# A change to a kernel

A Trainium2 kernel in Tile. Each change is traced through the code before it is run; then its result is given, and at the end why.

## The inputs

From the reference program:

~~~python
D_MODEL = 1024
BATCH = 1
SEQ = 512
DEPTH = 1
DEC_BATCH = 1
DEC_SEQ = 32
PAST_LEN = 256
CHUNK = 64
N_META = 16
D_FF = 2816
D_CONV = 1024
CONV_WIDTH = 3
N_HEADS = 16
QK_NOPE = 64
QK_ROPE = 32
QK_DIM = QK_NOPE + QK_ROPE
V_HEAD = 64
Q_LORA = 384
KV_LORA = 128
ROPE_THETA = 10000.0
RMS_EPS = 1e-6
Q_BLOCK = 128
NEG_INF = -1e30
COL_SIZES = (D_CONV, D_CONV, D_CONV, Q_LORA, KV_LORA, QK_ROPE, D_MODEL, D_MODEL)
D_IN_ALL = sum(COL_SIZES)
kernel_name = "hybrid_shortconv_mla_macaron_stream_step"
_drawn_inputs = setup_inputs
def setup_inputs(seed: int = 0) -> dict:
    key = jax.random.key(seed)
    ks = jax.random.split(key, 32)
    f32 = jnp.float32
    def nrm(k, shape, scale):
        return jax.random.normal(k, shape, f32) * scale
    def gain(k, dim):
        return 1.0 + 0.02 * jax.random.normal(k, (DEPTH, dim), f32)
    return {
        "x_prompt": nrm(ks[0], (BATCH, SEQ, D_MODEL), 1.0),
        "x_sample": nrm(ks[1], (DEC_BATCH, DEC_SEQ, D_MODEL), 1.0),
        "cache_conv": nrm(ks[2], (DEPTH, DEC_BATCH, CONV_WIDTH - 1, D_CONV), 1.0),
        "cache_kv_latent": nrm(ks[3], (DEPTH, DEC_BATCH, PAST_LEN, KV_LORA), 1.0),
        "cache_k_rope": nrm(ks[4], (DEPTH, DEC_BATCH, PAST_LEN, QK_ROPE), 1.0),
        "meta_tokens": nrm(ks[5], (N_META, D_MODEL), 1.0),
        "ffn1_norm": gain(ks[6], D_MODEL),
        "ffn1_w_gate": nrm(ks[7], (DEPTH, D_MODEL, D_FF), D_MODEL ** -0.5),
        "ffn1_w_up": nrm(ks[8], (DEPTH, D_MODEL, D_FF), D_MODEL ** -0.5),
        "ffn1_w_down": nrm(ks[9], (DEPTH, D_FF, D_MODEL), D_FF ** -0.5),
        "mix_norm": gain(ks[10], D_MODEL),
        "w_in_all": nrm(ks[11], (DEPTH, D_MODEL, D_IN_ALL), D_MODEL ** -0.5),
        "conv_w": nrm(ks[12], (DEPTH, CONV_WIDTH, D_CONV), CONV_WIDTH ** -0.5),
        "w_conv_out": nrm(ks[13], (DEPTH, D_CONV, D_MODEL), D_CONV ** -0.5),
        "q_a_norm": gain(ks[14], Q_LORA),
        "w_uq": nrm(ks[15], (DEPTH, Q_LORA, N_HEADS * QK_DIM), Q_LORA ** -0.5),
        "kv_a_norm": gain(ks[16], KV_LORA),
        "w_ukv": nrm(ks[17], (DEPTH, KV_LORA, N_HEADS * (QK_NOPE + V_HEAD)), KV_LORA ** -0.5),
        "q_norm": gain(ks[18], QK_DIM),
        "k_norm": gain(ks[19], QK_DIM),
        "w_mla_out": nrm(ks[20], (DEPTH, N_HEADS * V_HEAD, D_MODEL), (N_HEADS * V_HEAD) ** -0.5),
        "w_out_all": nrm(ks[21], (DEPTH, D_MODEL, D_MODEL), D_MODEL ** -0.5),
        "ffn2_norm": gain(ks[22], D_MODEL),
        "ffn2_w_gate": nrm(ks[23], (DEPTH, D_MODEL, D_FF), D_MODEL ** -0.5),
        "ffn2_w_up": nrm(ks[24], (DEPTH, D_MODEL, D_FF), D_MODEL ** -0.5),
        "ffn2_w_down": nrm(ks[25], (DEPTH, D_FF, D_MODEL), D_FF ** -0.5),
    }
def setup_inputs(seed=0):
    import zlib
    import numpy as np
    out = dict(_drawn_inputs(seed))
    spreads = {}
    factors = {'ffn1_norm': 4.803,
     'q_a_norm': 8.0,
     'kv_a_norm': 2.746,
     'q_norm': 8.0,
     'k_norm': 8.0,
     'ffn2_norm': 7.95,
     'cache_conv': 3.876}
    for name, (base, spread) in spreads.items():
        noise = np.random.default_rng([zlib.crc32(name.encode()), seed]).standard_normal(out[name].shape)
        drawn = base * np.exp(spread * noise) if base else spread * noise
        out[name] = __import__('jax').numpy.asarray(drawn.astype(out[name].dtype))
    for name, factor in factors.items():
        out[name] = (out[name] * factor).astype(out[name].dtype)
    return out
~~~

## The kernel

This version passes the check below. Parts that the changes do not touch are left out, as marked.

~~~python
from contextlib import ExitStack
from functools import partial
from itertools import chain
import numpy as np
import concourse.bacc as bacc
import concourse.bass as bass
import concourse.tile as tile
from concourse import mybir
from concourse._compat import with_exitstack
from concourse.bass_utils import run_bass_kernel_spmd
from concourse.masks import make_identity
F32 = mybir.dt.float32
F32R = mybir.dt.float32r
I32 = mybir.dt.int32
AF = mybir.ActivationFunctionType
ALU = mybir.AluOpType
AX = mybir.AxisListType
PSUM = bass.MemoryType.PSUM
DRAM = bass.MemoryType.DRAM
P = 128
D = 1024
KD = D // P
META, SAMP, SEQ, PAST = 16, 32, 512, 256
MS = META + SAMP
T = MS + SEQ
L = SAMP + SEQ
FF = 2816
NF = FF // P
HEADS, NOPE, ROPE, QK, VD = 16, 64, 32, 96, 64
HALF = ROPE // 2
QLORA, KVL = 384, 128
KQ = QLORA // P
EPS = 1e-6
CHUNK = 64
NOSYNC = mybir.DependencyInfo(mybir.DependencyClass.NoSync, mybir.DependencyReason.DATA)
NQ = SEQ // P
G = 4
NG = HEADS // G
OB, OC, OV = 0, D, 2 * D
OQ = 3 * D
OKV = OQ + QLORA
OGC = OKV + KVL + ROPE
OGM = OGC + D
KEYS = PAST + SAMP + META + SEQ
KP = PAST + SAMP
QP = 32
QW = QP + SAMP + SEQ
NEG = -1e30
WMAX = KD * P
OUT_ORDER = (0, 4, 1, 5, 2, 6, 3, 7)
class Pieces:
    def __init__(self, engine):
        self.engine = engine
    def __getattr__(self, name):
# ... lines 55 to 57 left out
        def pieces(out, a, b):
            n = out.shape[1]
            step = max(1, 256 // int(np.prod(out.shape[2:])))
            count = -(-n // step)
            cuts = [n * j // count for j in range(count + 1)]
            for lo, hi in zip(cuts, cuts[1:]):
                last = op(out[:, lo:hi], a[:, lo:hi], b[:, lo:hi])
            return last
        return pieces
@with_exitstack
def encoder_step(ctx: ExitStack, tc: tile.TileContext, i, o):
    nc = tc.nc
    V, S, PE, GP = nc.vector, nc.scalar, nc.tensor, Pieces(nc.gpsimd)
    def dma(out, in_):
        return nc.sync.dma_start(out, in_)
    def f(ap):
        return ap.bitcast(F32)
    gp = ctx.enter_context(tc.tile_pool(name="glob", bufs=1))
    wp = ctx.enter_context(tc.tile_pool(name="wts", bufs=3))
    dp = ctx.enter_context(tc.tile_pool(name="spill", bufs=1, space=DRAM))
    ident = gp.tile([P, P], F32, tag="ident", name="ident")
    make_identity(nc, ident)
    ones = gp.tile([P, 1], F32, tag="ones", name="ones")
    GP.memset(ones, 1.0)
    cT = gp.tile([P, 72], F32, tag="cT", name="cT")
    gkv = gp.tile([P, KVL], F32, tag="gkv", name="gkv")
    cs = gp.tile([P, 5, 2, HALF], F32, tag="cs", name="cs")
    xh = gp.tile([P, KD, T], F32R, tag="xh", name="xh")
    xl = gp.tile([P, KD, T], F32R, tag="xl", name="xl")
    r1 = gp.tile([P, 5], F32, tag="r1", name="r1")
    r2 = gp.tile([P, 5], F32, tag="r2", name="r2")
    r3 = gp.tile([P, 5], F32, tag="r3", name="r3")
    gqk = gp.tile([P, 2], F32, tag="gqk", name="gqk")
    y_dram = dp.tile([KD, P, T], F32, tag="y_dram", name="y_dram")
    cy_dram = dp.tile([KD, P, L], F32, tag="cy_dram", name="cy_dram")
    gt_dram = dp.tile([2 * KD, P, L], F32, tag="gt_dram", name="gt_dram")
    cb_dram = dp.tile([KD, P, L], F32, tag="cb_dram", name="cb_dram")
    at_dram = dp.tile([KD, P, L], F32, tag="at_dram", name="at_dram")
    G1, GM, G2, GQA, CW, CC = 0, 8, 16, 24, 27, 51
    def split(hi, lo, src, E=None):
        a = S.copy(hi, src)
        return a, (E or V).tensor_sub(lo, src, f(hi))
    def load(srcs, tiles=None, E=None):
        raw, hi, lo = tiles or (
            wp.tile([P, WMAX], F32, tag="wr", name="wr", bufs=2),
            wp.tile([P, WMAX], F32R, tag="wh", name="wh", bufs=3),
            wp.tile([P, WMAX], F32R, tag="wl", name="wl", bufs=3),
# ... lines 105 to 107 left out
        for src in srcs:
            k, c = src.shape[0] // P, src.shape[1]
            dma(
                raw[:, pos : pos + k * c].rearrange("p (k c) -> p k c", c=c),
                src.rearrange("(k p) c -> p k c", p=P),
            )
# ... lines 114 to 119 left out
            pos += k * c
        split(hi[:, :pos], lo[:, :pos], raw[:, :pos], E)
        return views[0] if len(views) == 1 else views
    def load_early(ws):
        tiles = [
            [wp.tile([P, WMAX], d, tag=t, name=t, bufs=b) for d, t, b in (
# ... lines 126 to 128 left out
        for k0, k1, E in ((0, KD // 2, V), (KD // 2, KD, GP)):
            for w, (raw, hi, lo) in zip(ws, tiles):
                c = slice(k0 * P, k1 * P)
                dma(
                    raw[:, c].rearrange("p (k c) -> p k c", c=P),
                    w[k0 * P : k1 * P].rearrange("(k p) c -> p k c", p=P),
                )
                split(hi[:, c], lo[:, c], raw[:, c], E)
        return [[t.rearrange("p (k c) -> p k c", c=P) for t in ts[1:]] for ts in tiles]
    def mm3(out, a, b, start, stop, onto=False):
        PE.matmul(out, a[0], b[0], start=start, stop=False, skip_group_check=onto)
        PE.matmul(out, a[0], b[1], start=False, stop=False, skip_group_check=onto)
        PE.matmul(out, a[1], b[0], start=False, stop=stop, skip_group_check=onto)
    def at_k(ops, k, cols=slice(None)):
        return ops[0][:, k, cols], ops[1][:, k, cols]
    def rsqrt(pool, out, v, tag):
        sh = list(v.shape)
        a = pool.tile(sh, F32, tag=tag + "a", name=tag + "a")
        b = pool.tile(sh, F32, tag=tag + "b", name=tag + "b")
        V.tensor_scalar(
            out.bitcast(I32), v.bitcast(I32), -0.5, 1597463007.0, op0=ALU.mult, op1=ALU.add
        )
        for _ in range(3):
            V.tensor_mul(a, out, out)
            V.scalar_tensor_tensor(b, a, -0.5, v, op0=ALU.mult, op1=ALU.mult)
            V.scalar_tensor_tensor(out, b, 1.5, out, op0=ALU.add, op1=ALU.mult)
# ... lines 155 to 167 left out
    def halves(ap, lo=0):
        return ap[:, lo:].rearrange("p (h n) -> p h n", n=(T - lo) // 2)
    def summed(pool, gain, lo, y):
        n = (T - lo) // 2
        KH = KD // 2
        xsh = pool.tile([P, KH, 4, n], F32R, tag="xsh", name="xsh")
        xsl = pool.tile([P, KH, 4, n], F32R, tag="xsl", name="xsl")
        def gates():
            return pool.tile([P, 2, 2 * n], F32, tag="tg", name="tg", bufs=3)
        def combine(k, after=None):
            z = gates()
            made = []
            for j in range(2):
                m = k + j * KH
                S.activation(z[:, j], y[:, m, lo:], AF.Identity, scale=cT[:, gain + m : gain + m + 1])
            c = gates().rearrange("p a (b n) -> p (a b) n", n=n)
            b11, b12, b21, b22 = (z[:, j // 2, (j % 2) * n : (j % 2 + 1) * n] for j in range(4))
            made.append(V.tensor_sub(c[:, 0], b11, b12))
# ... lines 186 to 193 left out
            if after:
                for x in made:
                    tc.add_manual_dep(x.ins, after.ins.name, NOSYNC, reason="later")
            return made[-1]
        return gates, (xsh, xsl), [partial(combine, k) for k in range(KH)]
    def ffn(pool, acc, one, wg, wu, wd, lo, y, R, w0, sums, before, done):
        n = (T - lo) // 2
        N2 = 2 * n
        KH = KD // 2
        HW = KH * P
        Rv = halves(R, lo)
        cols = [slice(lo + j * n, lo + (j + 1) * n) for j in range(2)]
        xs = (xh, xl)
        gates, (xsh, xsl), combine = sums
        a = {}
        def pair_tiles(p):
            if p not in a:
                a[p] = [
                    pool.tile([P, 2, N2], F32R, tag=t, name=t, bufs=3) for t in ("ah", "al")
                ]
            return a[p]
        def rows():
            return pool.tile([P, N2], F32, tag="tu", name="tu", bufs=2)
        def two(ap):
            return ap.rearrange("p (h n) -> p h n", n=n)
        def plain(p):
            ah, al = pair_tiles(p)
            w = w0 or [load([x[:, :P]]) for x in (wg, wu)]
            ps = [acc(), acc()]
            order = [(k, q) for k in OUT_ORDER for q in range(2)]
            if w0:
# ... lines 225 to 234 left out
            for x in (wg, wu):
                w = load([x[:, P : 2 * P]])
                ps.append(acc())
                for k in range(KD):
                    for q in range(2):
# ... lines 240 to 254 left out
        def moving(what):
            if what < 4:
                return lambda k: (xsh[:, k, what], xsl[:, k, what])
            k0, q = ((0, 0), (KH, 0), (KH, 1))[what - 4]
            return lambda k: at_k(xs, k0 + k, cols[q])
        X1, X2, X3, X4, B11, B21, B22 = (moving(j) for j in range(7))
        def fetch(w, p):
            c0 = 2 * p * P
            raw = [
                wp.tile([P, WMAX], F32, tag="wr", name="wr", bufs=2),
                pool.tile([P, WMAX], F32, tag="wq", name="wq", bufs=2),
            ]
            for j, t in enumerate(raw):
                c = c0 + (1 - j) * P
                dma(
                    t.rearrange("p (k c) -> p k c", c=P),
                    w[:, c : c + P].rearrange("(k p) c -> p k c", p=P),
                )
            return raw
        made_hi = []
        def operands(raw, after=None):
            def parts(*args):
                views, made = halved(*args)
                steps.extend(made)
                return views
            steps = []
            a11, a12, a21, a22 = (t[:, h * HW : (h + 1) * HW] for t in raw for h in range(2))
            sums = [pool.tile([P, 2 * HW], F32, tag="ws", name="ws", bufs=2) for _ in range(2)]
            s1, s3, s2, s4 = (t[:, h * HW : (h + 1) * HW] for t in sums for h in range(2))
            A = parts(raw[0], wp, "w", 3)
            steps.append(V.tensor_add(s1, a21, a22))
            steps.append(V.tensor_add(s3, a21, a11))
            B = parts(sums[0], pool, "y", 3)
# ... lines 288 to 291 left out
            if after:
                for j, x in enumerate(steps):
                    tc.add_manual_dep(x.ins, after[j > 1].ins.name, NOSYNC, reason="later")
            return views
        def halved(src, where, tag, bufs):
            hi, lo = (
                where.tile(list(src.shape), F32R, tag=tag + t, name=tag + t, bufs=bufs)
                for t in "hl"
            )
            made = split(hi, lo, src)
            return [
                [t[:, h * HW : (h + 1) * HW].rearrange("p (k c) -> p k c", c=P) for t in (hi, lo)]
                for h in range(src.shape[1] // HW)
            ], made
        def product(out, w, x, first=True):
            for k in range(KH):
                mm3(out, at_k(w, k), x(k), first and k == 0, k == KH - 1, not first)
        def kept(src):
            t = pool.tile([P, n], F32, tag="kept", name="kept", bufs=4)
            S.copy(t, src)
            return t
        def job(p, ops, finish, into):
# ... lines 314 to 327 left out
            u3 = pool.tile([P, n], F32, tag="kept", name="kept", bufs=4)
# ... lines 329 to 337 left out
        def plain_job(p, w, finish, into):
            out = into()
            for j in range(2):
                ops = load([w[:, (2 * p + j) * P : (2 * p + j + 1) * P]])
                ps = acc()
                for k in range(KD):
                    for q in range(2):
                        mm3(ps[:, q, :n], at_k(ops, k), at_k(xs, k, cols[q]), k == 0, k == KD - 1)
                S.copy(two(out(j)), ps[:, :, :n])
                yield
            finish()
            yield
        G = {}
        def gate_job(p, ops):
            def into():
                G[p] = gates()
                return lambda j: G[p][:, j]
            def finish():
                g = G[p]
                V.tensor_mul(g, g, R[:, None, lo:].to_broadcast([P, 2, N2]))
                S.activation(g, g, AF.Silu)
            return job(p, ops, finish, into) if ops else plain_job(p, wg, finish, into)
        def up_job(p, ops):
            u = []
            def into():
                u.extend(rows() for _ in range(2))
                return lambda j: u[j]
            def finish():
                ah, al = pair_tiles(p)
                for j in range(2):
                    V.tensor_mul(u[j], u[j], G[p][:, j])
                    split(ah[:, j], al[:, j], u[j], V if p == NF // 2 - 1 else GP)
            return job(p, ops, finish, into)
        def down(pairs, last):
            nf = 2 * len(pairs)
            r0 = 2 * pairs[0] * P
            group = {2: 4, 4: 2, 6: 1}[nf]
            ws = {}
            def weights(m):
                ws[m // group] = load([wd[r0 : r0 + nf * P, m * P : (m + group) * P]])
            def open_(m):
                if m and m % group == 0:
                    weights(m)
                return acc()
            def part(ps, m, j0, j1):
                w = ws[m // group]
                mc = slice((m % group) * P, (m % group + 1) * P)
                for j in range(j0, j1):
                    ah, al = a[pairs[j // 2]]
                    for q in range(2):
                        x = slice(q * n, (q + 1) * n)
                        mm3(
                            ps[:, q, :n], (w[0][:, j, mc], w[1][:, j, mc]),
                            (ah[:, j % 2, x], al[:, j % 2, x]), j == 0, j == nf - 1,
                        )
            def close(ps, m):
                t = two(rows())
                V.scalar_tensor_tensor(t, ps[:, :, :n], 0.5, Rv, op0=ALU.mult, op1=ALU.mult)
                V.tensor_add(halves(y[:, m], lo), halves(y[:, m], lo), t)
                if last:
                    done(m)
            weights(0)
            yield
            ahead = 2 if last else 0
            opened = []
            for m in range(ahead):
# ... lines 404 to 413 left out
            for m in range(ahead, KD):
# ... lines 415 to 417 left out
                yield
            if last:
                done(KD)
        chunks = [[0, 1], [2, 3], [4, 5], [6, 7], [8, 9, 10]]
# ... lines 422 to 430 left out
        for x, (make, w, p) in enumerate(jobs):
# ... lines 432 to 442 left out
            if x + 1 < len(jobs):
                ops = operands(raws[x + 1], combine and x == 0 and made[-2:])
                if "u3" in G:
                    tc.add_manual_dep(made_hi[0].ins, G["u3"].ins.name, NOSYNC, reason="later")
# ... lines 447 to 462 left out
    def gained(m, ysrc, gain, lo, sq, tmp):
        g = cT[:, gain + m : gain + m + 1]
        S.activation(xh[:, m, lo:], ysrc, AF.Identity, scale=g)
        V.scalar_tensor_tensor(
            xl[:, m, lo:], ysrc, g, f(xh[:, m, lo:]), op0=ALU.mult, op1=ALU.subtract
        )
        if m == 0:
            GP.tensor_mul(sq[:, lo:], ysrc, ysrc)
        else:
            GP.tensor_mul(tmp[:, lo:], ysrc, ysrc)
            GP.tensor_add(sq[:, lo:], sq[:, lo:], tmp[:, lo:])
    def token_rstd(pool, ps, sq, rstd, meta):
        ms = pool.tile([P, 5], F32, tag="ms", name="ms")
# ... lines 476 to 481 left out
        if meta:
            sqm = pool.tile([P, MS], F32, tag="sqm", name="sqm")
# ... lines 484 to 492 left out
    R1 = gp.tile([P, T], F32, tag="R", name="R1", bufs=2)
    R2 = gp.tile([P, T], F32, tag="R", name="R2", bufs=2)
    kvt = gp.tile([P, 5, KVL + ROPE], F32, tag="kvt", name="kvt")
    with ExitStack() as es:
        pool = es.enter_context(tc.tile_pool(name="ffn1", bufs=1, reuse_waits="tile"))
        y = pool.tile([P, KD, T], F32, tag="y", name="y")
        craw = pool.tile([P, P], F32, tag="craw", name="craw")
        qkr = pool.tile([2, QK], F32, tag="qkr", name="qkr")
        xp = pool.tile([P, 4, D], F32, tag="xsh", name="xp")
        xm = pool.tile([P, D], F32, tag="xsl", name="xm")
        ss = pool.tile([P, 5], F32, tag="ss", name="ss")
        ms1 = pool.tile([P, 5], F32, tag="ms", name="ms1")
        wg, wu, wd = (i[f"ffn1_w_{x}"][0] for x in ("gate", "up", "down"))
        psum1 = es.enter_context(tc.tile_pool(name="ps1", bufs=2, space=PSUM, reuse_waits="tile"))
        def acc():
            return psum1.tile([P, 2, 512], F32, tag="acc", name="acc")
        with tc.tile_pool(name="ps0", bufs=4, space=PSUM, reuse_waits="tile") as psum:
            def px():
                return psum.tile([P, 512], F32, tag="px", name="px")
            def rows(src, r, n):
                dma(craw[r : r + n], src)
# ... lines 514 to 546 left out
            for t, step in enumerate((3, 5, 8, 10, 6)):
                junk = pool.tile([P, D], F32, tag="tg", name="junk", bufs=3)
# ... lines 549 to 551 left out
                tc.add_manual_dep(x.ins, steps[step].ins.name, NOSYNC, reason="later")
            V.tensor_scalar(ms1, ss, 1.0 / D, EPS, op0=ALU.mult, op1=ALU.add)
            rsqrt(pool, r1, ms1, "nr")
        psum2 = es.enter_context(tc.tile_pool(name="ps1b", bufs=1, space=PSUM, reuse_waits="tile"))
        def one(tag):
            return psum2.tile([P, 512], F32, tag=tag, name=tag, bufs=2 if tag == "b" else 1)
        def before(step):
# ... lines 559 to 569 left out
            else:
                last = spread(one("b1"), one("b2"), r1, R1, MS, True)
                n = CC + 16
                ps = one("b")
# ... lines 574 to 577 left out
                V.tensor_copy(gqk[:QK], ps[:QK, :2])
                return last
        late = {}
        def done(m):
            if m == 0:
                late["yms"] = pool.tile([P, KD, MS], F32, tag="zh", name="yms")
                late["sq"] = pool.tile([P, T], F32, tag="xsl", name="sq")
                late["tmp"] = pool.tile([P, T], F32, tag="tg", name="sqt", bufs=3)
                late["wkv"] = pool.tile([P, KD, KVL + ROPE], F32, tag="xsh", name="wkv")
# ... lines 587 to 592 left out
            if m == KD - 2:
# ... lines 594 to 596 left out
                GP.memset(kvt[:, 4], 0.0)
        ffn(pool, acc, one, wg, wu, wd, 0, y, R1, w0, summed(pool, G1, 0, y), before, done)
        sq, wkv, yms = late["sq"], late["wkv"], late["yms"]
        for ts in ((0, 1), (2, 3), (4,)):
            ps = acc()
            for k0, k1 in ((0, KD - 1), (KD - 1, KD)):
                for t in ts:
# ... lines 604 to 610 left out
            for t in ts:
                n = P if t < 4 else MS
                S.copy(kvt[:n, t], ps[:n, t % 2, : KVL + ROPE])
        ps = acc()
        token_rstd(pool, ps[:, 0], sq, r2, True)
    es_early = ExitStack()
    early = es_early.enter_context(
        tc.tile_pool(name="early", bufs=1, side="right", reuse_waits="tile")
    )
    es_back = ctx.enter_context(ExitStack())
    with ExitStack() as es:
        pool = es.enter_context(tc.tile_pool(name="mix", bufs=1, reuse_waits="tile"))
        psum = es.enter_context(tc.tile_pool(name="ps2", bufs=2, space=PSUM, reuse_waits="tile"))
        def bank(tag):
            return psum.tile([P, 512], F32, tag=tag, name=tag)
        NL = L // 2
        KR = QK + 4
        MR = 96
        qh = early.tile([P, KQ, L], F32R, tag="qh", name="qh")
        ql = early.tile([P, KQ, L], F32R, tag="ql", name="ql")
        sqw = early.tile([P, 5 * G * QK], F32, tag="sqw", name="sqw")
        kvh = early.tile([P, 7 * P], F32R, tag="kvh", name="kvh")
        kvl = early.tile([P, 7 * P], F32R, tag="kvl", name="kvl")
        RR = early.tile([P, T], F32, tag="RR", name="RR")
        kpe = early.tile([P, 7, ROPE], F32, tag="kpe", name="kpe")
        sqq = early.tile([P, L], F32, tag="c1", name="sqq")
        NC = (T - META + 4) // 2
        EX = SEQ + 2 + SAMP + 2
        ext = early.tile([P, EX], F32, tag="ext", name="ext")
        cv = early.tile([P, EX - 2], F32, tag="cv", name="cv")
        rt = [early.tile([P, 5 * G * HALF], F32, tag=f"rt{j}", name="rt") for j in range(4)]
        pc = early.tile([P, 2, KVL], F32, tag="sqk", name="pc")
        dma(pc, i["cache_kv_latent"][0, 0].rearrange("(t p) c -> p t c", p=P))
        dma(kpe[:, 5:7], i["cache_k_rope"][0, 0].rearrange("(t p) c -> p t c", p=P))
        def q_latent(m):
            w = load([i["w_in_all"][0, :, OQ + m * P : OQ + (m + 1) * P]])
            g = cT[:, GQA + m : GQA + m + 1]
            for q in range(2):
                ps = bank("f")[:, :NL]
                c = slice(q * NL, (q + 1) * NL)
                x = slice(META + q * NL, META + (q + 1) * NL)
                for k in range(KD):
                    mm3(ps, at_k(w, k), at_k((xh, xl), k, x), k == 0, k == KD - 1)
# ... lines 654 to 675 left out
        q_latent(0)
        spread(bank("t"), bank("t"), r2, R2)
        GP.tensor_mul(RR, R2, R2)
        V.tensor_mul(kvt, kvt, r2[:, :, None].to_broadcast([P, 5, KVL + ROPE]))
# ... lines 680 to 682 left out
        sk = pool.tile([P, 5], F32, tag="sk", name="sk")
        rk5 = pool.tile([P, 5], F32, tag="rk5", name="rk5")
# ... lines 685 to 693 left out
        ssr = pool.tile([P, 7], F32, tag="ssr", name="ssr")
        sqr = pool.tile([P, 7, ROPE], F32, tag="sqr", name="sqr")
# ... lines 696 to 705 left out
        q_latent(1)
        ps = bank("t")
        for t in range(4):
            PE.transpose(ps[:, t * P : (t + 1) * P], kvt[:, t, :KVL], ident)
        split(kvh[:, :512], kvl[:, :512], ps)
        ps = bank("t")
        PE.transpose(ps[:, :MS], kvt[:MS, 4, :KVL], ident[:MS, :MS])
        for t in range(2):
# ... lines 714 to 717 left out
        kTh = pool.tile([P, KEYS], F32R, tag="kTh", name="kTh")
        kTl = pool.tile([P, KEYS], F32R, tag="kTl", name="kTl")
        qTh = pool.tile([P, QW], F32R, tag="qTh", name="qTh")
        qTl = pool.tile([P, QW], F32R, tag="qTl", name="qTl")
        NV = [META + (t + 1) * P for t in range(NQ)]
        PO = [sum(NV[:t]) for t in range(NQ)]
        pws = [pool.tile([P, sum(NV)], F32, tag=f"pw{j}", name="pw") for j in range(2)]
        NT = [512 - j * P for j in range(NQ)]
        pTh = [pool.tile([P, n], F32R, tag=f"pTh{j}", name="pTh") for j, n in enumerate(NT)]
        pTl = [pool.tile([P, n], F32R, tag=f"pTl{j}", name="pTl") for j, n in enumerate(NT)]
        pM = pool.tile([MR, 512], F32R, tag="pM", name="pM")
        NS = 2 * SAMP
        sTh = pool.tile([P, 3, NS], F32R, tag="sTh", name="sTh")
        sTl = pool.tile([P, 3, NS], F32R, tag="sTl", name="sTl")
        cm = pool.tile([P, KEYS + QW], F32, tag="K", name="cm", bufs=2)[QK:KR]
# ... lines 733 to 739 left out
        gs = pool.tile([P, 1], F32, tag="gs", name="gs")
# ... lines 741 to 743 left out
        ncv = pool.tile([P, 4, KD], F32, tag="ncv", name="ncv")
        C0 = META - 4
        st = {}
        def win(c):
            return i["w_in_all"][0, :, c : c + P]
        def w_mla(m):
            return i["w_mla_out"][0, :, m * P : (m + 1) * P]
        def conv_c(c):
            def use(q, ps, x):
                if q == 0:
                    st["c1"] = early.tile([P, 2 * NC], F32, tag="c1", name="c1")
                V.tensor_mul(st["c1"][:, q * NC : (q + 1) * NC], ps, RR[:, x])
            return win(OC + c * P), C0, NC, use
# ... lines 757 to 772 left out
                S.activation(cv, ext[:, : EX - 2], AF.Identity, scale=taps[0])
                tap = c1[:, : EX - 2]
                for j in (1, 2):
                    S.activation(tap, ext[:, j : j + EX - 2], AF.Identity, scale=taps[j])
                    GP.tensor_add(cv, cv, tap)
            return win(OV + c * P), C0, NC, use
        def conv_b(c):
            def use(q, ps, x):
                if q == 0:
                    st["b1"] = pool.tile([P, L], F32, tag="b1", name="b1")
                b1 = st["b1"]
                V.tensor_mul(b1[:, q * NL : (q + 1) * NL], ps, R2[:, x])
                if q == 1:
                    GP.tensor_mul(b1[:, :SAMP], b1[:, :SAMP], cv[:, SEQ + 2 :])
                    GP.tensor_mul(b1[:, SAMP:], b1[:, SAMP:], cv[:, :SEQ])
                    dma(cy_dram[c], b1)
            return win(OB + c * P), META, NL, use
        def spilled(w, dst, scaled):
            def use(q, ps, x):
                if q == 0:
                    st["b1"] = pool.tile([P, L], F32, tag="b1", name="b1")
                b1 = st["b1"][:, q * NL : (q + 1) * NL]
                if scaled:
                    V.tensor_mul(b1, ps, R2[:, x])
                else:
                    S.copy(b1, ps)
                if q == 1:
                    dma(dst, st["b1"])
            return w, META, NL, use
        def stream():
            units = []
            for c in range(KD):
                units += [conv_c(c), conv_v(c), conv_b(c)]
            units += [spilled(win(OGC + m * P), gt_dram[m], True) for m in range(2 * KD)]
            units += [
                spilled(i["w_conv_out"][0, :, m * P : (m + 1) * P], cb_dram[m], False)
                for m in range(KD)
            ]
            block = lambda u: load([u[0]], E=GP)
            w = block(units[0])
            for n, (_, lo, wd, use) in enumerate(units):
                if n == 5 * KD:
                    for k in range(KD):
                        raw = early.tile([P, L], F32, tag=("c1", "cv", "ext")[k % 3], name="raw")
                        dma(raw, cy_dram[k])
                        split(xh[:, k, META:], xl[:, k, META:], raw)
                for q in range(2):
                    ps = bank("f")[:, :wd]
                    x = slice(lo + q * wd, lo + (q + 1) * wd)
                    for k in range(KD):
                        mm3(ps, at_k(w, k), at_k((xh, xl), k, x), k == 0, k == KD - 1)
                        if (q, k) == (0, 3) and n + 1 < len(units):
                            nxt = block(units[n + 1])
                        yield 0.345
                    use(q, ps, x)
                done_units.append(n)
                w = nxt
        def first_outs():
            for m in range(AHEAD):
                w = load([w_mla(m)], E=GP)
                if m == 0:
                    t = psum.tile([P, 2, 512], F32, tag="s", name="s", bufs=1)
                    ps = [t[:, q, :NL] for q in range(2)]
                else:
                    ps = [bank("f")[:, :NL] for q in range(2)]
                outs.append((w, ps))
                for k in range(KD - 1):
                    for q in range(2):
                        x = slice(q * NL, (q + 1) * NL)
                        mm3(ps[q], at_k(w, k), at_k((vh, vl), k, x), k == 0, False)
                        yield 0.345
        def last_outs():
            for m, (w, ps) in enumerate(outs):
                for q in range(2):
                    x = slice(q * NL, (q + 1) * NL)
                    mm3(ps[q], at_k(w, KD - 1), at_k((vh, vl), KD - 1, x), False, True)
                    V.tensor_mul(gates[m][:, x], ps[q], gates[m][:, x])
                V.tensor_add(gates[m], gates[m], convs[m])
        AHEAD = 2
        outs = []
        done_units = []
        filler = chain(stream(), first_outs())
        debt = [0.0]
        def fill(us):
            debt[0] += us
            while debt[0] > 0:
                t = next(filler, None)
                if t is None:
                    return
                debt[0] -= t
        def expand_kv(pr, us):
            kw = load(
                [i["w_ukv"][0, :, pr * 2 * P : (pr + 1) * 2 * P]],
                [
                    pool.tile([P, 2 * P], d, tag=t, name=t)
                    for d, t in ((F32, "wkr"), (F32R, "wkh"), (F32R, "wkl"))
                ],
            )
            K = pool.tile([P, 7, 2, QK], F32, tag="K", name="K", bufs=2)
            VV = pool.tile([P, 7, 2, 2, VD], F32R, tag="VV", name="VV", bufs=2)
            Vh, Vl = VV[:, :, :, 0], VV[:, :, :, 1]
            for t in range(7):
                ps = bank("acc")[:, : 2 * P]
                c = slice(t * P, (t + 1) * P)
                mm3(ps, (kvh[:, c], kvl[:, c]), at_k(kw, 0), True, True)
                ps = ps.rearrange("p (h c) -> p h c", c=P)
                S.copy(K[:, t, :, :NOPE], ps[:, :, :NOPE])
                split(Vh[:, t], Vl[:, t], ps[:, :, NOPE:])
                fill(us)
            VM = pool.tile([MR, 2, VD], F32R, tag="VM", name="VM", bufs=2)
            for j, v in enumerate((Vh, Vh, Vl)):
                GP.tensor_copy(VM[32 * j : 32 * (j + 1)], f(v[32:64, 4]))
            sq = early.tile([P, 7, 2, NOPE], F32, tag="sqk", name="sqk")
            GP.tensor_mul(sq, K[:, :, :, :NOPE], K[:, :, :, :NOPE])
            vk = pool.tile([P, 7, 2], F32, tag="vk", name="vk")
            rk = pool.tile([P, 7, 2], F32, tag="rk", name="rk")
            V.reduce_sum(vk, sq, axis=AX.X)
            V.tensor_add(vk, vk, ssr[:, :, None].to_broadcast([P, 7, 2]))
            V.tensor_scalar(vk, vk, 1.0 / QK, EPS, op0=ALU.mult, op1=ALU.add)
            rsqrt(pool, rk, vk, "ka")
            V.tensor_mul(
                K[:, :, :, :NOPE], K[:, :, :, :NOPE],
                rk[:, :, :, None].to_broadcast([P, 7, 2, NOPE]),
            )
            V.tensor_mul(
                K[:, :, :, NOPE:], kpe[:, :, None, :].to_broadcast([P, 7, 2, ROPE]),
                rk[:, :, :, None].to_broadcast([P, 7, 2, ROPE]),
            )
            return K, VV, VM
        def expand_q(g, us):
            w = load(
                [i["w_uq"][0, :, g * G * QK : (g + 1) * G * QK]],
                [sqw]
                + [early.tile([P, KQ * G * QK], F32R, tag=t, name=t) for t in ("wqh", "wql")],
            )
            Q = pool.tile([P, 5, G, QK], F32, tag="Q", name="Q", bufs=2)
            for t in range(5):
                ps = bank("acc")[:, : G * QK]
                c = slice(SAMP + t * P, SAMP + (t + 1) * P) if t < 4 else slice(0, P)
                for k in range(KQ):
                    mm3(ps, at_k((qh, ql), k, c), at_k(w, k), k == 0, k == KQ - 1)
                S.copy(Q[:, t], ps.rearrange("p (h c) -> p h c", c=QK))
                fill(us)
# ... lines 916 to 918 left out
            vq = pool.tile([P, 5, G], F32, tag="vq", name="vq")
            rr = pool.tile([P, 5, G], F32, tag="rr", name="rr")
# ... lines 921 to 936 left out
        def turn(h, K, Q, us):
            e = h % 2
            h = h % G
            pk = bank("acc")
            for t in range(4):
                PE.transpose(pk[:QK, t * P : (t + 1) * P], K[:, t, e], ident)
# ... lines 943 to 946 left out
            )
            pk = bank("acc")
            for t in range(4):
                PE.transpose(pk[:QK, t * P : (t + 1) * P], Q[:, t, h], ident)
            cq = slice(QP + SAMP, QW)
            split(qTh[:QK, cq], qTl[:QK, cq], pk[:QK])
            fill(us)
            pk = bank("acc")
            for t in range(2):
                PE.transpose(pk[:QK, t * P : (t + 1) * P], K[:, 5 + t, e], ident)
# ... lines 957 to 966 left out
        def score(out, q0, k0, n):
            mm3(
                out,
                (qTh[:KR, q0 : q0 + P], qTl[:KR, q0 : q0 + P]),
                (kTh[:KR, k0 : k0 + n], kTl[:KR, k0 : k0 + n]),
                True,
                True,
            )
        def pv(t):
            return pws[h % 2][:, PO[t] : PO[t] + NV[t]]
        def soft(nm, sm, col, src, dst, rows=slice(0, P)):
            V.tensor_reduce(
                nm[rows, col : col + 1], src, axis=AX.XY if len(src.shape) == 3 else AX.X,
                op=ALU.max, negate=True,
            )
            return S.activation(
                dst, src, AF.Exp, bias=nm[rows, col : col + 1], accum_out=sm[rows, col : col + 1]
            )
        def sample_values(VV, at, pS):
            n = 2 * SAMP
            ps = bank("t")
            for j in range(2):
                PE.transpose(
# ... lines 990 to 994 left out
            fill(1.4)
            ov = bank("t")
            for j, (t, r) in enumerate(((5, P), (6, P), (4, SAMP))):
                mm3(
# ... lines 999 to 1004 left out
            so = pool.tile([2 * SAMP, P], F32, tag="so", name="so")
            S.copy(so, ov[:n, :P])
            ov = bank("t")
            PE.transpose(ov[:, :n], so, ident[:n, :n])
            for h in range(2):
                half = slice(h * VD, (h + 1) * VD)
                V.tensor_copy(at[half, :SAMP], ov[half, h * SAMP : (h + 1) * SAMP])
        KV = {0: expand_kv(0, 0.4)}
        ps = bank("t")
        for t in range(4):
            PE.matmul(
# ... lines 1016 to 1019 left out
        mq = pool.tile([P, 5], F32, tag="mq", name="mq")
        rq = pool.tile([P, 5], F32, tag="rq", name="rq")
        rq2 = pool.tile([P, 5], F32, tag="rq2", name="rq2")
# ... lines 1023 to 1032 left out
        rsqrt(pool, rq, mq, "kr")
        V.tensor_mul(rq, rq, r2)
        V.tensor_mul(rq2, rq, rq)
        Qs = {0: expand_q(0, 0.1)}
        fill(17.0)
        turn(0, KV[0][0], Qs[0], 2.6)
        fill(0.8)
        for h in range(HEADS):
            g, pr, e = h // G, h // 2, h % 2
            if e == 0:
                at = pool.tile([P, L], F32, tag="at", name="at")
                pS = pool.tile([P, KP], F32, tag="pS", name="pS")
            K, VV, VM = KV[pr]
            pw = pws[e]
            nm = pool.tile([P, 5], F32, tag="nm", name="nm", bufs=2)
            sm = pool.tile([P, 5], F32, tag="sm", name="sm", bufs=2)
            inv = pool.tile([P, 5], F32, tag="inv", name="inv", bufs=2)
            q0 = QP + SAMP
            ps = psum.tile([P, 2, 512], F32, tag="s", name="s", bufs=1)
            score(ps[:, 0, :192], q0, KP, 192)
            score(ps[:, 0, 192 : 192 + NV[1]], q0 + P, KP, NV[1])
            score(ps[:, 1, : NV[2]], q0 + 2 * P, KP, NV[2])
            soft(nm, sm, 0, ps[:, 0, : NV[0]], pv(0))
            soft(nm, sm, 1, ps[:, 0, 192 : 192 + NV[1]], pv(1))
            soft(nm, sm, 2, ps[:, 1, : NV[2]], pv(2))
            rows = slice(SAMP * e, SAMP * (e + 1))
            pss = bank("t")
            score(pss[:, :KP], QP - SAMP * e, 0, KP)
            fill(3.8)
            ps = psum.tile([P, 2, 512], F32, tag="s", name="s", bufs=1)
            n = NV[3] // 2
            for j in range(2):
                score(ps[:, j, :n], q0 + 3 * P, KP + j * n, n)
            soft(nm, sm, 3, ps[:, :, :n], pv(3).rearrange("p (j n) -> p j n", n=n))
            V.reciprocal(inv[:, :4], sm[:, :4])
            for t in range(NQ - 1, -1, -1):
                V.tensor_scalar_mul(pv(t), pv(t), inv[:, t : t + 1])
            last = soft(nm, sm, 4, pss[rows, :KP], pS[rows], rows)
            V.reciprocal(inv[rows, 4:5], sm[rows, 4:5])
            V.tensor_scalar_mul(pS[rows], pS[rows], inv[rows, 4:5])
            if h + 1 < HEADS:
                turn(h + 1, KV[(h + 1) // 2][0], Qs[(h + 1) // G], 2.6)
            if h % G == 1 and g + 1 < NG:
                Qs[g + 1] = expand_q(g + 1, 0.0)
            elif e == 0 and pr + 1 < HEADS // 2:
                KV[pr + 1] = expand_kv(pr + 1, 0.3)
            else:
                fill(2.2)
            if h == HEADS - 2:
                while len(done_units) <= 5 * KD:
                    next(filler)
                es_early.close()
                back = es_back.enter_context(
                    tc.tile_pool(name="back", bufs=1, side="right", reuse_waits="tile")
                )
                vh = back.tile([P, KD, L], F32R, tag="vh", name="vh")
                vl = back.tile([P, KD, L], F32R, tag="vl", name="vl")
                raws = [back.tile([P, L], F32, tag=f"raw{j}", name="raw") for j in range(3)]
                mixed = [back.tile([P, L], F32, tag=f"mixed{j}", name="mixed") for j in range(2 * AHEAD)]
                gates, convs = mixed[:AHEAD], mixed[AHEAD:]
                for k in range(KD - 1):
                    raw = raws[k % 3]
                    dma(raw, at_dram[k])
                    split(vh[:, k], vl[:, k], raw)
            if h == HEADS - 1:
                def behind(x):
                    tc.add_manual_dep(x.ins, last.ins.name, NOSYNC, reason="later")
                for m in range(AHEAD):
                    sc = back.tile([P, L], F32, tag=f"raw{m}", name="sc")
                    dma(sc, gt_dram[m])
                    behind(S.activation(sc, sc, AF.Sigmoid))
                    dma(convs[m], cb_dram[m])
                    GP.tensor_mul(convs[m], convs[m], sc)
                    dma(gates[m], gt_dram[KD + m])
                    behind(S.activation(gates[m], gates[m], AF.Sigmoid))
            for j in range(NQ):
                ps = bank("t")
                for t in range(j, NQ):
                    a = PO[t] + META + j * P
                    PE.transpose(ps[:, (t - j) * P : (t - j + 1) * P], pw[:, a : a + P], ident)
                split(pTh[j], pTl[j], ps[:, : NT[j]])
                fill(0.5)
            ps = bank("t")
            for t in range(NQ):
                PE.transpose(
                    ps[:32, t * P : (t + 1) * P], pw[:, PO[t] : PO[t] + 32], ident
                )
            S.copy(pM[:32], ps[:32])
            V.tensor_sub(pM[32:64], ps[:32], f(pM[:32]))
            S.copy(pM[64:], ps[:32])
            fill(1.0)
            ov = bank("t")
            for j in range(NQ):
                vj = VV[:, j, e].rearrange("p s c -> p (s c)")
                for x in (pTh[j], pTl[j]):
                    PE.matmul(ov[:, 512 - NT[j] :], vj, x, start=j == 0 and x is pTh[j], stop=j == NQ - 1 and x is pTl[j])
            PE.matmul(ov[:VD], VM[:, e], pM, start=False, stop=True, skip_group_check=True)
            half = slice(e * VD, (e + 1) * VD)
            other = slice((1 - e) * VD, (2 - e) * VD)
            S.copy(at[half, SAMP:], ov[other])
            V.tensor_add(at[half, SAMP:], ov[half], at[half, SAMP:])
            if e:
                sample_values(VV, at, pS)
                if pr < KD - 1:
                    dma(at_dram[pr], at)
                else:
                    split(vh[:, pr], vl[:, pr], at)
            fill(0.6)
        fill(1e9)
        last_outs()
        ps = bank("t")
        PE.transpose(ps[: 4 * KD, :P], ncv.rearrange("p j c -> p (j c)"), ident)
        nco = pool.tile([4 * KD, P], F32, tag="nco", name="nco")
        V.tensor_copy(nco, ps[: 4 * KD, :P])
        for j in range(2):
            dma(o[2][0, 0, j].rearrange("(c p) -> c p", p=P), nco[j * KD : (j + 1) * KD])
            dma(o[5][0, 0, j].rearrange("(c p) -> c p", p=P), nco[(2 + j) * KD : (3 + j) * KD])
    with ExitStack() as es:
        es2 = es.enter_context(ExitStack())
        yp = es.enter_context(tc.tile_pool(name="y2", bufs=1, reuse_waits="tile"))
        y = yp.tile([P, KD, T], F32, tag="y", name="y")
        sq = yp.tile([P, T], F32, tag="sq", name="sq")
        psum = es2.enter_context(tc.tile_pool(name="ps3", bufs=4, space=PSUM, reuse_waits="tile"))
        late = es2.enter_context(tc.tile_pool(name="late", bufs=1, reuse_waits="tile"))
        tmp = late.tile([P, T], F32, tag="sqt", name="sqt")
        R3 = gp.tile([P, T], F32, tag="R", name="R3", bufs=2)
        NL = L // 2
        def two(ap):
            return ap.rearrange("p (h n) -> p h n", n=NL)
        def w_out(m):
            return i["w_out_all"][0, :, m * P : (m + 1) * P]
        def project(w, ops, k0=0, k1=KD, into=None):
            w, ps = into or (load([w]), psum.tile([P, 2, 512], F32, tag="acc", name="late"))
            for k in range(k0, k1):
                for q in range(2):
                    x = slice(q * NL, (q + 1) * NL)
                    mm3(ps[:, q, :NL], at_k(w, k), at_k(ops, k, x), k == 0, k == KD - 1)
            return ps[:, :, :NL] if k1 == KD else (w, ps)
        def gate(m):
            sg = late.tile([P, L], F32, tag="sg", name="sg", bufs=4)
            dma(sg, gt_dram[m])
            S.activation(sg, sg, AF.Sigmoid)
            return sg
        mh = late.tile([P, KD, L], F32R, tag="mh", name="mh")
        ml = late.tile([P, KD, L], F32R, tag="ml", name="ml")
        for m in range(AHEAD):
            split(mh[:, m], ml[:, m], gates[m])
        for m in range(AHEAD, KD):
            sc = gate(m)
            cb = late.tile([P, L], F32, tag="cb", name="cb", bufs=2)
            dma(cb, cb_dram[m])
            GP.tensor_mul(cb, cb, sc)
            sg = gate(KD + m)
            ps = project(w_mla(m), (vh, vl))
            V.tensor_mul(two(sg), ps, two(sg))
            V.tensor_add(sg, sg, cb)
            split(mh[:, m], ml[:, m], sg)
        es_back.close()
        es_sums = es.enter_context(ExitStack())
        xpool = es_sums.enter_context(
            tc.tile_pool(name="sums", bufs=1, side="right", reuse_waits="tile")
        )
        gates, X, combine = summed(xpool, G2, META, y)
        sums = gates, X, []
        opened = []
        for j, m in enumerate(OUT_ORDER):
            if j == 0:
                opened = [project(w_out(x), (mh, ml), 0, KD - 1) for x in (0, 4)]
            if j < 2:
                ps = project(None, (mh, ml), KD - 1, KD, opened[j])
            else:
                ps = project(w_out(m), (mh, ml))
            yo = late.tile([P, L], F32, tag="yo", name="yo", bufs=2)
            dma(yo, y_dram[m, :, META:])
# ... lines 1207 to 1211 left out
        pool = es.enter_context(tc.tile_pool(name="ffn2", bufs=1, reuse_waits="tile"))
        psum = es.enter_context(tc.tile_pool(name="ps4", bufs=2, space=PSUM, reuse_waits="tile"))
        def acc():
            return psum.tile([P, 2, 512], F32, tag="acc", name="acc")
        def one(tag):
            return psum.tile([P, 512], F32, tag=tag, name=tag, bufs=2 if tag == "b" else 1)
        def before(step):
            if step == 0:
                token_rstd(pool, one("b"), sq, r3, False)
            else:
                return spread(one("b1"), one("b2"), r3, R3, SAMP)
        def emit(m):
# ... lines 1224 to 1230 left out
            ot = pool.tile([P, 4, P], F32, tag="tu", name="ot", bufs=2)
            os = pool.tile([SAMP, P], F32, tag="kept", name="os", bufs=4)
# ... lines 1233 to 1237 left out
        def done(m):
            if m > 0:
                emit(m - 1)
        ffn(
            pool, acc, one, i["ffn2_w_gate"][0], i["ffn2_w_up"][0], i["ffn2_w_down"][0],
            META, y, R3, None, sums, before, done,
        )
_OUTS = [
# ... lines 1246 to 1264 left out
def build(inputs):
    nc = bacc.Bacc("TRN2", target_bir_lowering=False, num_devices=1, dynamic_dma_scratch_size=1024)
    arrays, ins = {}, {}
    for name, a in list(inputs.items()) + list(constants().items()):
        a = np.ascontiguousarray(a)
        arrays[f"in_{name}_dram"] = a
        ap = nc.dram_tensor(
            f"in_{name}_dram", a.shape, mybir.dt.from_np(a.dtype), kind="ExternalInput"
        ).ap()
        ins[name] = ap
    outs = [
        nc.dram_tensor(f"out_{n}_dram", s, F32, kind="ExternalOutput").ap()
        for n, s in enumerate(_OUTS)
    ]
    with tile.TileContext(nc, schedule_with_timeline_sim=True) as tc:
        encoder_step(tc, ins, outs)
    return nc, arrays
def kernel(**inputs):
    nc, arrays = build(inputs)
    r = run_bass_kernel_spmd(nc, [arrays], core_ids=[0])
    return tuple(r.results[0][f"out_{n}_dram"] for n in range(len(_OUTS)))
~~~

## The check

Each version is built for the chip and then run in the instruction-level simulator with its race detector on. The run must end, and the outputs must be finite and agree with the reference within bounds. A version can fail by a data race, a semaphore race, a deadlock, NaN or inf, wrong values, a read of memory that it has not written, or a refusal by the build. The simulator fills memory that was never written with NaN and refuses most reads of bytes that still belong to an earlier tile. Tile gives a tile its slot at its first write; tiles of one tag take their slots in the order in which the code first writes them, while other ready work may be reordered; a deadlock over slots is found when the kernel is built.

## Change 1, to the kernel above

~~~diff
--- before.py
+++ after.py
@@ -834,7 +834,7 @@
                     t = psum.tile([P, 2, 512], F32, tag="s", name="s", bufs=1)
                     ps = [t[:, q, :NL] for q in range(2)]
                 else:
-                    ps = [bank("f")[:, :NL] for q in range(2)]
+                    ps = [bank("f" if m == 1 else "acc")[:, :NL] for q in range(2)]
                 outs.append((w, ps))
                 for k in range(KD - 1):
                     for q in range(2):
@@ -848,7 +848,7 @@
                     mm3(ps[q], at_k(w, KD - 1), at_k((vh, vl), KD - 1, x), False, True)
                     V.tensor_mul(gates[m][:, x], ps[q], gates[m][:, x])
                 V.tensor_add(gates[m], gates[m], convs[m])
-        AHEAD = 2
+        AHEAD = 3
         outs = []
         done_units = []
         filler = chain(stream(), first_outs())
@@ -1094,17 +1094,6 @@
                     raw = raws[k % 3]
                     dma(raw, at_dram[k])
                     split(vh[:, k], vl[:, k], raw)
-            if h == HEADS - 1:
-                def behind(x):
-                    tc.add_manual_dep(x.ins, last.ins.name, NOSYNC, reason="later")
-                for m in range(AHEAD):
-                    sc = back.tile([P, L], F32, tag=f"raw{m}", name="sc")
-                    dma(sc, gt_dram[m])
-                    behind(S.activation(sc, sc, AF.Sigmoid))
-                    dma(convs[m], cb_dram[m])
-                    GP.tensor_mul(convs[m], convs[m], sc)
-                    dma(gates[m], gt_dram[KD + m])
-                    behind(S.activation(gates[m], gates[m], AF.Sigmoid))
             for j in range(NQ):
                 ps = bank("t")
                 for t in range(j, NQ):
@@ -1139,6 +1128,16 @@
                     split(vh[:, pr], vl[:, pr], at)
             fill(0.6)
         fill(1e9)
+        def behind(x):
+            tc.add_manual_dep(x.ins, last.ins.name, NOSYNC, reason="later")
+        for m in range(AHEAD):
+            sc = back.tile([P, L], F32, tag=f"raw{m}", name="sc")
+            dma(sc, gt_dram[m])
+            behind(S.activation(sc, sc, AF.Sigmoid))
+            dma(convs[m], cb_dram[m])
+            GP.tensor_mul(convs[m], convs[m], sc)
+            dma(gates[m], gt_dram[KD + m])
+            behind(S.activation(gates[m], gates[m], AF.Sigmoid))
         last_outs()
         ps = bank("t")
         PE.transpose(ps[: 4 * KD, :P], ncv.rearrange("p j c -> p (j c)"), ident)
~~~

### Trace

1. The diff, hunk by hunk.
 - `first_outs`: for `m == 2` the two PSUM tiles come from tag "acc" instead of "f". The pool is `ps2`.
 - `AHEAD = 3`: one more trip in `first_outs` and `last_outs`; `mixed` has 6 tiles instead of 4; `gates` and `convs` have 3 each; the late loops split at 3.
 - The gate block (`sc`, `convs`, `gates`, tags raw0 to raw2, DRAM `gt_dram` and `cb_dram`) leaves head 15.
 - The same block reappears after `fill(1e9)` and before `last_outs()`.

2. PSUM banks. Tags f, t and acc hold one bank each with `bufs=2`, which is 6 banks. Tag "s" is `[P, 2, 512]` F32 with one buffer, which is 2 banks. The sum is 8 before and after. Three open outputs need 6 banks: m=0 holds "s", m=1 holds both "f", m=2 holds both "acc". That leaves "t" for the rest.

3. Can m=2 hold "acc" while another user waits for it? Users of `bank("acc")` are `expand_kv`, `expand_q` and `turn`. The last `turn` is `turn(h + 1, ...)` at h=14, under `if h + 1 < HEADS`. The last `expand_kv` is at h=12 (pr+1=7) and the last `expand_q` is at h=9. `vh` is created at h=14 after that `turn`, and `first_outs` reads `vh`. Its "acc" tiles are therefore first written after every other "acc" tile. Head 15 uses "s" and "t"; the printed banks of `sample_values` are "t". No later request for "acc" exists in this pool, so no slot cycle forms here.

4. Can m=0 take "s" before head 15's two "s" tiles? The `stream` units and the `fill` amounts are not touched, and `first_outs` still starts with m=0 at the same yield count. At h=14 the loop stops with at least 41 of the 48 units done. Some of `turn` is left out, so the exact count is not formed, but the diff does not move the start point. The extra m=2 only comes after m=1 in the generator. The relation of m=0 to head 15 is unchanged.

5. Weight slots. `load` takes wh and wl with `bufs=3`, and wr with `bufs=2`. `outs` keeps w for m=0, 1 and 2 until `last_outs` reads `at_k(w, KD - 1)`. Is a fourth tile needed meanwhile? Unit 47 makes no next block because `n + 1 < len(units)` fails, and its matmuls precede those of m=0. In wh and wl the load of m=2 waits only for unit 47's slot. `expand_kv` and `expand_q` bring their own tiles and are finished. The next `load` is `w_mla(3)` in the late loop, after `last_outs` in code order. Three tiles in three slots is an exact fit, and the release of m=0's slot depends only on the `last_outs` matmuls, which precede it on PE. raw tiles are released after their split.

6. Accumulation in the new banks. For m=2 the code opens with `k == 0` as start on each of two separate "acc" banks, runs k=0..6, then `last_outs` adds k=7 with start False and stop True. The PSUM page of the Trainium skill says a first matmul clears the written bits of the bank and quadrants it covers, and that two groups open at once in the same bank and quadrant cannot both open with such a matmul. Here q=0 and q=1 are in different banks and no other tile enters them. The sum survives. VectorE reads one PSUM operand, `ps[q]`, with an SBUF gate, which is legal.

7. Does `vh[:, 7]` exist when read? Head 15 has e=1 and pr=7, so `split(vh[:, pr], vl[:, pr], at)` runs before `fill(1e9)` and `last_outs`. Columns 0 to 6 are written at h=14 from `at_dram[0..6]`; pair 6 was stored at h=13. All three m use only those.

8. The moved block, trips m=0, 1, 2. `sc` takes tag `raw{m}`; `raws` has tags raw0, raw1 and raw2, so raw2 exists at the right size. The last reads of those slots are the splits for k=6 (raw0), k=4 (raw1) and k=5 (raw2), all emitted at h=14. `gates = mixed[:3]` and `convs = mixed[3:]` are six distinct tiles. Each is written by DMA before the activation, the GpSimd multiply and `last_outs`.

9. DRAM sources. `gt_dram[m]` and `gt_dram[8 + m]` come from units 24 to 39, and `cb_dram[0..2]` from units 40, 41 and 42. Would `cb_dram[2]` be read before its store? At the new place `fill(1e9)` has drained the whole filler, so unit 42's `dma(dst, st["b1"])` is earlier in code and becomes a tracked dependency. At the old place only unit 40 was guaranteed by the while loop; the move makes the third read ordered independently of the fill count.

10. Names and manual edges. `last` is the `soft(nm, sm, 4, ...)` activation of h=15, still bound after the loop. The edge orders two ScalarE instructions, the sigmoid behind an activation emitted earlier. It agrees with code order, so it adds no cycle. `gates` and `convs` are bound at h=14, and the later rebinding of `gates` by `summed` comes after their last use in `split(mh[:, m], ml[:, m], gates[m])`.

11. SBUF space. `back`: vh and vl 34,816 B, raws 6,528, mixed 13,056, total 54,400 (was 50,048). The printed `early` tiles total: qh/ql 13,056, sqw 7,680, kvh/kvl 7,168, RR 2,240, kpe 896, c1 2,192, ext 2,192, cv 2,184, rt 5,120, sqk 3,584, wqh/wql 9,216, which is 55,528 B. The enlarged `back` fits in the space that `early` vacates, so the `mix` phase peak does not rise.

12. Late phase, with `back` still open: glob about 45,632, wts 32,768, y2 20,160, late 54,464, back 54,400, total about 207,424 B. The Trainium skill's SBUF page gives 224 KiB active and about 208 KiB (212,992 B) after the usual 16 KiB scratch; the kernel asks for 1,024 B of scratch, so the margin is wider. `sums` at 47,872 B opens after `back` closes. No overflow appears in the printed tiles.

13. The tail. `range(AHEAD)` splits gates 0, 1, 2 into mh and ml, and `range(AHEAD, KD)` covers 3 to 7, so all eight columns are written once. `last_outs` applies sigmoid gate times product plus the conv part, the same formula as the late loop.

14. Weighing. The riskiest new access is the hold of both "acc" slots together with all three wh/wl slots until `last_outs`. The first is closed by the `turn` guard `if h + 1 < HEADS`, the second by `bufs=3` with no load in between. Space in the late phase is the remaining small doubt. The forecast is that the version passes.

Verdict before the run: it passes the check (chance of passing: 90 in 100).

### Result

The version passed the check.

## Why change 1 passed

A near version produced NaN or inf:

~~~text
NonfiniteError: cb_dram_82 has 69632 nan elements, 100%
~~~

From that version to this one:

~~~diff
--- before.py
+++ after.py
@@ -1095,15 +1095,4 @@
                     dma(raw, at_dram[k])
                     split(vh[:, k], vl[:, k], raw)
-            if h == HEADS - 1:
-                def behind(x):
-                    tc.add_manual_dep(x.ins, last.ins.name, NOSYNC, reason="later")
-                for m in range(AHEAD):
-                    sc = back.tile([P, L], F32, tag=f"raw{m}", name="sc")
-                    dma(sc, gt_dram[m])
-                    behind(S.activation(sc, sc, AF.Sigmoid))
-                    dma(convs[m], cb_dram[m])
-                    GP.tensor_mul(convs[m], convs[m], sc)
-                    dma(gates[m], gt_dram[KD + m])
-                    behind(S.activation(gates[m], gates[m], AF.Sigmoid))
             for j in range(NQ):
                 ps = bank("t")
@@ -1140,4 +1129,14 @@
             fill(0.6)
         fill(1e9)
+        def behind(x):
+            tc.add_manual_dep(x.ins, last.ins.name, NOSYNC, reason="later")
+        for m in range(AHEAD):
+            sc = back.tile([P, L], F32, tag=f"raw{m}", name="sc")
+            dma(sc, gt_dram[m])
+            behind(S.activation(sc, sc, AF.Sigmoid))
+            dma(convs[m], cb_dram[m])
+            GP.tensor_mul(convs[m], convs[m], sc)
+            dma(gates[m], gt_dram[KD + m])
+            behind(S.activation(gates[m], gates[m], AF.Sigmoid))
         last_outs()
         ps = bank("t")
~~~

The place most easily broken is `dma(convs[m], cb_dram[m])` for m = 2. `cb_dram[m]` is stored by unit 40 + m of `stream`, through `dma(dst, st["b1"])` when q is 1. The loop `while len(done_units) <= 5 * KD` stops once 41 units are done, so it guarantees only unit 40, that is `cb_dram[0]`. Later units come only as the `fill` calls reach them.

In the near version the gate block stood under `if h == HEADS - 1`, before the transposes of head 15. With `AHEAD = 3` it read up to `cb_dram[2]`, and the message reports a `cb_dram` tensor that is 100% NaN: 69632 = 128 × 544, one `[P, L]` slice, never written. The slice is likely m = 2, since unit 42's store comes last of the three; the message gives no index.

Here the block follows `fill(1e9)`, which runs the filler to its end, so all 48 units and their stores are emitted before the read. Tile then sees a write followed by a read and orders them. The rule, from the code and the message, is that for a read of a DRAM tensor a dependency arises only on a write emitted earlier. In the kernel with `AHEAD = 2`, `cb_dram[0]` was guarded by the loop and `cb_dram[1]` only by the amount of `fill` before head 15's block.

The trace in hindsight. Step 9 decided it: it named unit 42's store and the drain by `fill(1e9)`. Step 11 holds: the listed parts are 13,056 + 7,680 + 7,168 + 2,240 + 896 + 2,192 + 2,192 + 2,184 + 5,120 + 3,584 + 9,216 = 55,528. `sqq` and `raw` use tag c1 at 2,176 B, but the largest c1 tile is `2 * NC` = 548 floats, 2,192 B. `back` at 54,400 B fits. Step 4 did not form the exact count of finished units because of left-out lines, and step 12's late total counts only the printed tiles; the pass settles both for the build and simulator. A chip is not run.

To carry over. When a read-ahead count over a spilled DRAM tensor is raised while a generator emits the stores, check that the generator has provably emitted the last slice's store before the code that reads it.
